# A change to a kernel

A Trainium2 kernel in Tile. Each change is traced through the code before it is run; then its result is given, and at the end why.

## The inputs

From the reference program:

~~~python
D_MODEL = 1024
BATCH = 1
SEQ = 512
DEPTH = 1
GRID_W = 64
CTX_LEN = 256
N_MOD = 6
EPS = 1e-6
NEG_INF = -1e30
D_MIX = D_MODEL
NA_HEAD_DIM = 64
D_NA = D_MIX // 2
NA_HEADS = D_NA // NA_HEAD_DIM
NA_WIN_H = 8
NA_WIN_W = 16
RPB_H = 2 * NA_WIN_H - 1
RPB_W = 2 * NA_WIN_W - 1
D_HY = D_MIX // 4
HY_ORDER = 2
HY_SHORT = 3
HY_EMB = 33
HY_FILT = 64
HY_FAST_DECAY = 0.3
HY_SLOW_DECAY = 1.5
HY_TARGET = 1e-2
D_CF = D_MIX - D_NA - D_HY
CF_KERNEL = 31
D_IN = 3 * D_NA + (HY_ORDER + 1) * D_HY + 2 * D_CF
N_EXPERTS = 16
EC_CAPACITY = 2
EXPERT_FF = 2 * D_MODEL
kernel_name = 'hybrid_na_hyena_conformer_ecmoe_dit'
~~~

The reference program's inputs, by name, type and shape:

~~~text
x: float32 [1, 512, 1024]
c: float32 [1, 1024]
ctx: float32 [1, 256, 1024]
c_ctx: float32 [1024]
w_mod: float32 [1, 1024, 6144]
b_mod: float32 [1, 6144]
norm1_g: float32 [1, 1024]
norm2_g: float32 [1, 1024]
w_in: float32 [1, 1024, 2816]
na_rpb: float32 [1, 8, 15, 31]
hy_short_w: float32 [1, 3, 768]
hy_short_b: float32 [1, 768]
hy_filt_w1: float32 [1, 33, 64]
hy_filt_b1: float32 [1, 64]
hy_filt_freq: float32 [1, 64]
hy_filt_w2: float32 [1, 64, 64]
hy_filt_b2: float32 [1, 64]
hy_filt_w3: float32 [1, 64, 1024]
hy_bias_d: float32 [1, 2, 256]
cf_dw_w: float32 [1, 31, 256]
cf_dw_b: float32 [1, 256]
cf_ln_g: float32 [1, 256]
cf_ln_b: float32 [1, 256]
w_out: float32 [1, 1024, 1024]
router_w: float32 [1, 1024, 16]
expert_w1: float32 [1, 16, 1024, 2048]
expert_w3: float32 [1, 16, 1024, 2048]
expert_w2: float32 [1, 16, 2048, 1024]
final_norm_g: float32 [1024]
~~~

## The kernel

This version passes the check below. Parts that the changes do not touch are left out, as marked.

~~~python
import math
from collections import deque
from contextlib import ExitStack
import concourse.bass as bass
import concourse.tile as tile
from concourse import mybir
from concourse._compat import with_exitstack
FT = mybir.dt.float32
FR = mybir.dt.float32r
I32 = mybir.dt.int32
U32 = mybir.dt.uint32
AF = mybir.ActivationFunctionType
OP = mybir.AluOpType
AX = mybir.AxisListType
PSUM = bass.MemoryType.PSUM
D = 1024
S = 512
NCTX = 256
E = 16
CAP = 64
FF = 2048
EPS = 1e-6
NU = 21
RPBW = 63
P1 = {}
_n = 0
for _name, _w in (("c", 8), ("cc", 8), ("n1", 8), ("n2", 8), ("sw", 18), ("sb", 6), ("cw", 62), ("cb", 2),
                  ("lg", 2), ("lb", 2), ("rw", 128), ("fw1", 64), ("fw2", 128), ("fb", 3)):
    P1[_name] = slice(_n, _n + _w)
    _n += _w
P1N = _n
C1 = {}
_n = 0
for _name, _w in (("id", 128), ("mask", 96)):
    C1[_name] = slice(_n, _n + _w)
    _n += _w
C1N = _n
KB = [0, 8, 24, 32]
TYPE = [0, 1, 1, 2]
OFF = [15, 7, -1]
@with_exitstack
def hybrid_kernel(ctx: ExitStack, tc: tile.TileContext, a, out: bass.AP):
    nc = tc.nc
    small = ctx.enter_context(tc.tile_pool(name="small", bufs=1))
    big = ctx.enter_context(tc.tile_pool(name="big", bufs=NU))
    work = ctx.enter_context(tc.tile_pool(name="work", bufs=9))
    psum = ctx.enter_context(tc.tile_pool(name="psum", bufs=2, space=PSUM))
    used = [0]
    ready = {}
    limit = [12]
    def U(name, dt=FT):
        used[0] += 1
        assert used[0] <= NU, name
        return big.tile([128, 2048], dt, name=name, tag="U")
    loads = deque()
    def pump(keep=0):
        while loads and loads[0] is not None and used[0] < NU - keep and len(ready) < limit[0]:
            loads.popleft()()
    def free(k=1, keep=0):
        used[0] -= k
        pump(keep)
    def free_only(k=1):
        used[0] -= k
    def psA(name="psA"):
        return psum.tile([128, 512], FT, name=name, tag="A", bufs=4)
    def psT(name="psT"):
        return psum.tile([128, 512], FT, name=name, tag="T", bufs=2)
    def psY(name="psY"):
        return psum.tile([128, 512], FT, name=name, tag="Y", bufs=2)
    def W(name="w", dt=FT):
        return work.tile([128, 514], dt, name=name, tag="w")[:, 0:512]
    mm = nc.tensor.matmul
    alt = [0]
    def copy(out_, in_):
        alt[0] ^= 1
        if alt[0]:
            nc.scalar.activation(out_, in_, AF.Copy)
        else:
            nc.vector.tensor_copy(out_, in_)
    p1 = small.tile([128, P1N], FT, name="p1")
    nc.scalar.dma_start(p1, a["p1"])
    c1 = small.tile([128, C1N], FT, name="c1")
    nc.scalar.dma_start(c1, a["c1"])
    ident = c1[:, C1["id"]]
    bmod = small.tile([32, 512], FT, name="bmod", tag="s2")
    nc.scalar.dma_start(bmod, a["bmod"])
    eps = small.tile([128, 1], FT, name="eps")
    nc.vector.memset(eps, EPS)
    ones = small.tile([128, 128], FT, name="ones")
    nc.vector.memset(ones, 1.0 / 256.0)
    g1bc = small.tile([128, D], FT, name="g1bc")
    A1 = small.tile([128, 2, 8], FT, name="A1")
    B1 = small.tile([128, 2, 8], FT, name="B1")
    A2 = small.tile([128, 8], FT, name="A2")
    B2 = small.tile([128, 8], FT, name="B2")
    rwA = small.tile([128, 8, 32], FT, name="rwA")
    nc.vector.memset(rwA, 0.0)
    rsum = small.tile([128, 16], FT, name="rsum")
# ... lines 99 to 102 left out
    rwB = small.tile([128, 16], FT, name="rwB")
    def small_t(name, n, dt=FT, bufs=4):
        return work.tile([128, n], dt, name=name, tag=name, bufs=bufs)
    def rsqrt_mean(dst, ss, n):
        v = small_t("rv", n)
        t = small_t("rt", n)
        y = small_t("ry", n, I32)
        nc.vector.tensor_scalar(v, ss, 1.0 / D, EPS, op0=OP.mult, op1=OP.add)
        nc.vector.tensor_scalar(y, v.bitcast(I32), -0.5, 1597463007.0, op0=OP.mult, op1=OP.add)
        nc.vector.tensor_scalar(v, v, -0.5, None, op0=OP.mult)
        yf = y.bitcast(FT)
        for i in range(3):
            if n == 1:
                nc.vector.scalar_tensor_tensor(t, yf, v, yf, op0=OP.mult, op1=OP.mult)
            else:
                nc.vector.tensor_mul(t, yf, yf)
                nc.vector.tensor_mul(t, t, v)
            nc.vector.scalar_tensor_tensor(dst if i == 2 else yf, t, 1.5, yf, op0=OP.add, op1=OP.mult)
    x = a["x"].rearrange("(b p) d -> p b d", p=128)
    def load(key, src, view=lambda t: t):
        def go():
            t = U("ld")
            nc.sync.dma_start(view(t), src)
            ready[key] = t
        loads.append(go)
    def take(key):
        while key not in ready:
            assert loads and used[0] < NU, key
            go = loads.popleft()
            if go is not None:
                go()
        return ready.pop(key)
    def load_x(tag, i):
        def go():
            t = U("ld")
            nc.sync.dma_start(t.rearrange("p (b d) -> p b d", b=2), x[:, 2 * i:2 * i + 2])
            ready[tag, i] = t
        loads.append(go)
    v512 = lambda t: t.rearrange("p (k n) -> p k n", n=512)
    def load_dz():
        t = U("ld")
        nc.sync.dma_start(t[0:33, 1024:1536], a["zt"])
        nc.sync.dma_start(t[0:1, 1536:2048], a["drow"])
        nc.sync.dma_start(t[:, :1024].rearrange("p (j n) -> p j n", n=256),
                          a["decay"].rearrange("(j p) n -> p j n", p=128))
        ready["dz"] = t
    loads.append(load_dz)
    load_x("x", 0)
    def load_w3():
        t = U("ld")
        nc.sync.dma_start(t[0:64, :1024], a["fw3"])
        nc.sync.dma_start(t[64:128, :1024], a["fw3"])
        ready["fw3"] = t
    loads.append(load_w3)
    load_x("x", 1)
    def load_wm(g, k):
        c0 = 512 * ADA_C0[g]
        if g < 2:
            load(("wm", g, k), a["w_mod"][k * 128:(k + 1) * 128, c0:c0 + 2048])
        else:
            load(("wm", g, k), a["w_mod"][k * 256:(k + 1) * 256, c0:c0 + 1024].rearrange("(k p) n -> p k n", p=128),
                 lambda t: t.rearrange("p (k n) -> p k n", n=1024))
    ADA_C0 = [0, 4, 8, 10]
    def load_win(c, u):
        n, c0 = CH[c]
        w_in = a["w_in"][:, c0:c0 + n]
        kk = 2048 // n
        load(("win", c, u), w_in[u * kk * 128:(u + 1) * kk * 128].rearrange("(k p) n -> p k n", p=128),
             lambda t: t.rearrange("p (k n) -> p k n", n=n))
    CH = {"cf": (512, 2304), "hy0": (512, 1536), "hy1": (256, 2048), "q": (512, 0), "k": (512, 512), "v": (512, 1024)}
    for k in range(8):
        load_wm(0, k)
        if k == 3:
            load("dft", a["dft"].rearrange("(j p) f -> p j f", p=128), v512)
    load_win("cf", 0)
    load_win("cf", 1)
    load_wm(1, 0)
    load_win("hy1", 0)
    for k in range(1, 8):
# ... lines 182 to 184 left out
        if k == 5:
            load("wf", a["wf"].rearrange("(j p) m f -> p j (m f)", p=128), lambda t: t.rearrange("p (j n) -> p j n", n=1024))
    load_win("hy0", 1)
    load("wi", a["wi"].rearrange("(j p) m t -> p j (m t)", p=128), v512)
    for k in range(4):
        load_wm(2, k)
    load("ctx", a["ctx"].rearrange("(j p) d -> p j d", p=128), lambda t: t.rearrange("p (k n) -> p k n", n=1024))
    for c in "qvk":
        if c != "q":
            loads.append(None)
        load_win(c, 0)
        load_win(c, 1)
    loads.append(None)
    for u in (1, 0):
        for n in range(2):
            load(("wo", n, u), a["w_out"][u * 512:(u + 1) * 512, n * 512:(n + 1) * 512].rearrange("(k p) n -> p k n", p=128),
                 v512)
            if u and not n:
                load_x("xr", 0)
                load_x("xr", 1)
    for e in range(E):
        for k in range(8):
            load(("w1", e, k), a["w1"][e, k * 128:(k + 1) * 128, :])
            load(("w3", e, k), a["w3"][e, k * 128:(k + 1) * 128, :])
        if e == 0:
            for k in range(4):
                load_wm(3, k)
        for j in range(8):
            load(("w2", e, j), a["w2"][e, j * 256:(j + 1) * 256].rearrange("(k p) n -> p k n", p=128),
                 lambda t: t.rearrange("p (k n) -> p k n", n=1024))
    def norm_rows(src, n, dst, ss, name):
        for i in range(n):
            nc.scalar.activation(dst[i], src[i], AF.Square, accum_out=ss[:, i:i + 1])
        rs = small.tile([128, n], FT, name=name)
        rsqrt_mean(rs, ss[:, :n], n)
        for i in range(n):
            nc.vector.tensor_scalar(dst[i], src[i], rs[:, i:i + 1], None, op0=OP.mult)
    xa = [take(("x", 0)), take(("x", 1))]
    ss = small.tile([128, 4], FT, name="ssx")
    xn = [U("xn0"), U("xn1")]
    pump(8)
    half = lambda t, i: t[:, i * D:(i + 1) * D]
    norm_rows([half(xa[b // 2], b % 2) for b in range(4)], 4, [half(xn[b // 2], b % 2) for b in range(4)], ss, "rsx")
    free_only(2)
    hr = [U("hr0"), U("hr1")]
    def transpose_rows(src, n, dst, ncol):
        for i in range(n):
            for k4 in range(2):
                p = psT("pT")
                for k in range(4):
                    nc.tensor.transpose(p[:, k * 128:(k + 1) * 128],
                                        src[i][:, (4 * k4 + k) * 128:(4 * k4 + k + 1) * 128], ident)
                copy(dst(k4, i), p.rearrange("p (k n) -> p k n", n=128) if n == 2 else
                     p.rearrange("p (k r c) -> p k r c", r=2, c=64))
    transpose_rows([half(xn[b // 2], b % 2) for b in range(4)], 4,
                   lambda k4, b: v512(hr[k4]).rearrange("p k (c r) -> p k r c", r=8)[:, :, 2 * b:2 * b + 2], 512)
    free_only(2)
    sc2 = small.tile([128, 2, 8], FT, name="sc2")
    nc.scalar.activation(sc2.rearrange("p v k -> p (v k)"), p1[:, 0:16], AF.Silu)
    SC = small.tile([128, 8, 32], FT, name="SC")
# ... lines 245 to 250 left out
    TWO_PI = 2 * math.pi
    C_HI = 6.28125
    C_MID = float(int((TWO_PI - C_HI) * 2 ** 21)) / 2 ** 21
    C_LO = TWO_PI - C_HI - C_MID
    MAGIC = 12582912.0
    def filt_layer(dst, w, rhs, b):
        m = dst.shape[0]
        ps = psA("pF")
# ... lines 259 to 302 left out
    K = []
# ... lines 304 to 317 left out
    def adaln(g):
        ncol, c0 = ADA[g]
        ps = psY("pM")
# ... lines 321 to 339 left out
        def bcast(dst, i, m):
            q = psY("pB")
            for j, r in enumerate(i):
                mm(q[m * j:m * j + m], ident[pr, r:r + 1].to_broadcast([32 * ncol, m]), row[pr], start=True, stop=True)
            copy(dst, q)
# ... lines 345 to 351 left out
        mT = work.tile([128, 4, 8], FT, name="mT", tag="mT", bufs=2)
# ... lines 353 to 355 left out
        def ab(dst, j, v, gain):
            d = dst.rearrange("p (j b) -> p j b", j=2)
            if gain is None:
                nc.vector.tensor_copy(d, m4[:, j:j + 2, v])
            else:
                nc.vector.scalar_tensor_tensor(d, m4[:, j:j + 2, v], 1.0, gain.rearrange("p (j b) -> p j b", j=2),
                                               op0=OP.add, op1=OP.mult)
# ... lines 363 to 370 left out
        else:
# ... lines 372 to 377 left out
            nc.vector.tensor_scalar(rwB, q[:, 0:16], -1.0, None, op0=OP.mult)
        yield
    ADA_KEEP = [6, 5, 5, 3]
    ADA = [(4, 0), (4, 4), (2, 8), (2, 10)]
    sm, df = filt_out()
    for _ in adaln(0):
        pass
    def modulate_split(src, n, v, name):
        nu = (8 * n) // 2048
        hi = [U(name + "h", FR) for _ in range(nu)]
        lo = [U(name + "l", FR) for _ in range(nu)]
        per = 2048 // n
        at = lambda t, k: t[k // per].rearrange("p (k n) -> p k n", n=n)[:, k % per]
        for k in range(8):
            nc.vector.tensor_scalar(src(k), src(k), A1[:, v, k:k + 1], B1[:, v, k:k + 1], op0=OP.mult, op1=OP.add)
            nc.scalar.activation(at(hi, k), src(k), AF.Copy)
            nc.vector.tensor_sub(at(lo, k), src(k), at(hi, k).bitcast(FT))
        return (lambda k: at(hi, k)), (lambda k: at(lo, k))
    hh, hl = modulate_split(lambda k: v512(hr[k // 4])[:, k % 4], 512, 0, "h")
    free_only(2)
    spectrum(sm, df)
    pump(6)
    def split(raw, keep):
        hi = U("wh", FR)
        lo = U("wl", FR)
        for i in range(4):
            s = slice(i * 512, (i + 1) * 512)
            nc.scalar.activation(hi[:, s], raw[:, s], AF.Copy)
            nc.gpsimd.tensor_sub(lo[:, s], raw[:, s], hi[:, s].bitcast(FT))
        free(1, keep)
        return hi, lo
    def mm3(ps, l, r, start, stop):
        mm(ps, l[0], r[0], start=start, stop=False)
        mm(ps, l[0], r[1], start=False, stop=False)
        mm(ps, l[1], r[0], start=False, stop=stop)
    mixh, mixl = {}, {}
    def mix_alloc(i):
        mixh[i] = U(f"mixh{i}", FR)
        mixl[i] = U(f"mixl{i}", FR)
    def mix_store(i, k, src):
        h = v512(mixh[i])[:, k]
        nc.scalar.activation(h, src, AF.Copy)
        nc.vector.tensor_sub(v512(mixl[i])[:, k], src, h.bitcast(FT))
    glu = U("glu")
    ycv = U("ycv")
    glt = [glu[:, i * 1024:i * 1024 + 542] for i in range(2)]
    yc = [v512(ycv)[:, i] for i in range(2)]
    tr = lambda t: t.rearrange("p (r c) -> p c r", r=8)
    cr = lambda t: t.rearrange("p (c r) -> p c r", r=8)
    for i in range(2):
        nc.vector.memset(glt[i][:, 0:15], 0.0)
        nc.vector.memset(glt[i][:, 527:542], 0.0)
    cw = p1[:, P1["cw"]].rearrange("p (i k) -> p i k", i=2)
    sig = {}
    def evac_cf(m, ps):
        if m >= 2:
            sig[m - 2] = W("sig")
            nc.scalar.activation(sig[m - 2], ps, AF.Sigmoid)
        else:
            nc.vector.tensor_mul(tr(glt[m][:, 15:527]), cr(ps), cr(sig[m]))
    def conv_cf():
        for i in range(2):
            nc.vector.tensor_scalar(yc[i], glt[i][:, 0:512], cw[:, i, 0:1],
                                    p1[:, P1["cb"].start + i:P1["cb"].start + i + 1], op0=OP.mult, op1=OP.add)
            for j in range(1, 31):
                nc.vector.scalar_tensor_tensor(yc[i], glt[i][:, j:j + 512], cw[:, i, j:j + 1], yc[i],
                                               op0=OP.mult, op1=OP.add)
                if j % 2 == 0:
                    yield
    def ln_cf():
        ps = psY("pL")
# ... lines 449 to 451 left out
        for i in range(2):
            nc.vector.tensor_sub(yc[i], yc[i], ps)
            sq.append(W("sq"))
            nc.scalar.activation(sq[i], yc[i], AF.Square)
        yield
        ps = psY("pL")
        for i in range(2):
# ... lines 459 to 461 left out
        nc.scalar.activation(sd, ps, AF.Sqrt, bias=eps)
# ... lines 463 to 473 left out
    def evac_hy(i, ps):
# ... lines 475 to 478 left out
        u = work.tile([128, 514], FT, name="u", tag="w")
# ... lines 480 to 487 left out
    def hyena():
# ... lines 489 to 492 left out
        for o in range(2):
# ... lines 494 to 511 left out
            Y = U("Y")
# ... lines 513 to 548 left out
    HALF = [slice(0, 64), slice(64, 128)]
    def evac_q(m, ps):
        if m % 2 == 0:
            Q.append(U("Q", FR))
        for s in range(2):
            r, o = HALF[s], HALF[1 - s]
            c = slice((2 * (m % 2) + s) * 512, (2 * (m % 2) + s + 1) * 512)
            nc.scalar.activation(Q[-1][r, c], ps[r], AF.Copy, scale=-0.125)
            nc.vector.scalar_tensor_tensor(Q[-1][o, c], ps[r], -0.125, Q[-1][r, c].bitcast(FT), op0=OP.mult, op1=OP.subtract)
    def dup_k(hi, lo, ps):
        for s in range(2):
            r, o = HALF[s], HALF[1 - s]
            nc.scalar.activation(hi[s][r], ps[r], AF.Copy)
            nc.scalar.activation(hi[s][o], ps[r], AF.Copy)
            nc.vector.tensor_sub(lo[r], ps[r], hi[s][r].bitcast(FT))
    def evac_k(m, ps):
        t = KK[m]
        dup_k([t[:, 0:512], t[:, 512:1024]], t[:, 1024:1536], ps)
    def evac_v(b, ps):
        if b == 0:
            kv["v"] = U("v")
        copy(v512(kv["v"])[:, b], ps)
    PKEEP = [11]
    PK = [2, 4, 2, 1]
    def project(c, ntile, evac, order=None, ctx_part=None, keep=0):
        n, _ = CH[c]
# ... lines 575 to 577 left out
        parts = []
# ... lines 579 to 603 left out
    def drive(main, *bg):
        bg = [b for b in bg if b is not None]
        for _ in main:
            for b in list(bg):
                if next(b, "end") == "end":
                    bg.remove(b)
        return bg
    def finish(*gens):
        for g in gens:
            for _ in g:
                pass
# ... lines 615 to 623 left out
    def ctx_prep():
# ... lines 625 to 628 left out
        ssc = small.tile([128, 2], FT, name="ssc")
# ... lines 630 to 642 left out
    finish(ctxp, hyg)
    def ctx_k(parts):
        ch, cl = kv["hc"]
        KK.extend([U("KK", FR) for _ in range(4)])
        kv["kcl"] = U("kcl", FR)[:, 0:1024].rearrange("p (m n) -> p m n", n=256)
        for m2 in range(2):
            ps = psA("pC").rearrange("p (m n) -> p m n", n=256)
            for mi in range(2):
# ... lines 651 to 656 left out
                dup_k([t[:, 1536:1792], t[:, 1792:2048]], kv["kcl"][:, m], ps[:, mi])
    def ctx_v(parts):
        ch, cl = kv["hc"]
        for j in range(2):
            ps = psA("pC")
            s = slice(j * 128, (j + 1) * 128)
            for kg in range(8):
                hi, lo = parts[kg // 4]
                mm3(ps, (ch(kg)[:, s], cl(kg)[:, s]), (hi[:, kg % 4], lo[:, kg % 4]), kg == 0, kg == 7)
                if kg == 3:
                    yield
            copy(vc[:, j], ps)
            yield
# ... lines 670 to 674 left out
    mask = c1[:, C1["mask"]].rearrange("p (t n) -> p t n", t=3)
    rp = a["rpb"]
    TM = {}
    def build_tm(hp):
        TM[hp] = U("tm").rearrange("p (n w) -> p n w", w=256)
        nc.gpsimd.memset(TM[hp][:, 6], 0.0)
        for s in range(2):
            g = W("g")[:, 0:8 * RPBW]
            src = bass.AP(tensor=rp.tensor, offset=rp.offset + (2 * hp + s) * 15 * RPBW,
                          ap=[[1, 16], [RPBW, 8], [1, 7 * RPBW + 48]])
            nc.gpsimd.dma_start(g[:, 0:7 * RPBW + 48], src)
            gv = g.rearrange("p (r w) -> p w r", w=RPBW)
            for t in range(3):
                nc.gpsimd.tensor_sub(TM[hp][:, 2 * t + s].rearrange("p (j r) -> p j r", r=8),
                                     mask[:, t, :, None].to_broadcast([128, 32, 8]),
                                     gv[:, 46 - OFF[t]:(14 - OFF[t] if OFF[t] < 15 else None):-1, ::-1])
    parts = []
    for u in range(2):
        parts.append([t.rearrange("p (k n) -> p k n", n=512) for t in split(take(("win", "k", u)), 5)])
    ctx_k(parts)
    free_only(2)
    build_tm(0)
    loads.popleft()
    pump()
    wov = {}
    def load_wo(n, u, keep):
        hi, lo = split(take(("wo", n, u)), keep)
        wov[n, u] = (v512(hi), v512(lo))
    pss = [psA("pP") for _ in range(4)]
    for u in range(2):
        for m in range(4):
            s = slice(m * 128, (m + 1) * 128)
            for k in range(4):
                hi, lo = parts[u]
                mm3(pss[m], (hi[:, k, s], lo[:, k, s]), (hh(4 * u + k), hl(4 * u + k)), u + k == 0, u + k == 4)
            if u:
                evac_k(m, pss[m])
        if u == 0:
            free_only(2)
            load_wo(0, 1, 2)
    free(6, 4)
    vodd = U("vodd")
    vv = v512(kv["v"])
    vo = v512(vodd)
    for i in range(3):
        nc.gpsimd.dma_start(vo[0:64, i], vv[64:128, i])
        nc.gpsimd.dma_start(vo[64:128, i], vv[0:64, i + 1])
    mix_alloc(0)
    def out_part(n):
        for b in range(4):
            ps = psA("pX")
            for k in range(4):
                mm3(ps, [v512(m[1])[:, k, 128 * b:128 * b + 128] for m in (mixh, mixl)],
                    [w[:, k] for w in wov[n, 1]], k == 0, k == 3)
                yield
            s = slice(n * 512, (n + 1) * 512)
            t = W("t")
            nc.vector.tensor_mul(t, ps, g1bc[:, s])
            nc.gpsimd.tensor_add(xblk(b)[:, s], xblk(b)[:, s], t)
    xblk = lambda b: xr[b // 2][:, (b % 2) * D:(b % 2 + 1) * D]
    tok = small.tile([128, 4], FT, name="tok")
    nc.gpsimd.iota(tok, pattern=[[128, 4]], base=0, channel_multiplier=1, allow_small_or_imprecise_dtypes=True)
    aff2 = small.tile([16, 256], FT, name="aff2")
    ssq = small.tile([128, 4, 2], FT, name="ssq")
    affT = small.tile([16, 512], FT, name="affT")
    rsT = small.tile([128, 4], FT, name="rsT")
    def scores(hp, b, s):
        r = HALF[s]
        qt, kk = Q[hp // 2], KK[hp]
        q0 = (2 * (hp % 2) + s) * 512 + 128 * b
        q = qt[:, q0:q0 + 128]
        k0 = 8 * KB[b]
        ps = psA("pS")
        mm(ps[:, 0:256], q, kk[:, s * 512 + k0:s * 512 + k0 + 256], start=True, stop=False)
        mm(ps[:, 0:256], q[r], kk[r, 1024 + k0:1024 + k0 + 256], start=False, stop=True)
        mm(ps[:, 256:512], q, kk[:, 1536 + 256 * s:1792 + 256 * s], start=True, stop=False)
        mm(ps[:, 256:512], q[r], kv["kcl"][r, hp], start=False, stop=True)
        p = W("P")
        i = 2 * TYPE[b] + s
        m2 = small_t("m2", 4, bufs=6)
        nc.vector.tensor_tensor_reduce(out=p.rearrange("p (a n) -> p a n", a=2), in0=ps.rearrange("p (a n) -> p a n", a=2),
                                       in1=TM[hp][:, i:7:6 - i], scale=1.0, scalar=3e38,
                                       op0=OP.add, op1=OP.min, accum_out=m2[:, 0:1])
        nc.scalar.activation(p, p, AF.Exp, scale=-1.0, bias=m2[:, 0:1], accum_out=m2[:, 1:2])
        nc.vector.reciprocal(m2[:, 2:3], m2[:, 1:2])
        nc.vector.tensor_scalar(p, p, m2[:, 2:3], None, op0=OP.mult)
        return p
    def ptrans(p):
        t = psT("pT")
        for i in range(4):
            nc.tensor.transpose(t[:, i * 128:(i + 1) * 128], p[:, i * 128:(i + 1) * 128], ident)
        pt = W("PT")
        copy(pt, t)
        return pt
    def av(b, hp, pts):
        ps = psY("pO")
        for i in range(4):
            for s in range(2):
                h = 2 * hp + s
                v = vblk(KB[b] + 16 * i) if i < 2 else vc[:, i - 2]
                mm(ps[64 * s:64 * s + 64, 0:128], v[:, 64 * h:64 * h + 64], pts[s][:, i * 128:(i + 1) * 128],
                   start=(i == 0), stop=(i == 3))
        h = tr(v512(mixh[0])[:, hp])[:, 16 * b:16 * b + 16]
        nc.scalar.activation(h, cr(ps[:, 0:128]), AF.Copy)
        nc.vector.tensor_sub(tr(v512(mixl[0])[:, hp])[:, 16 * b:16 * b + 16], cr(ps[:, 0:128]), h.bitcast(FT))
    def attention():
        ps = deque()
        pend = deque()
        steps = [(hp, b, s) for hp in range(4) for b in range(4) for s in range(2)]
        parts = [out_part(0), out_part(1)]
        build_tm(1)
        for i in range(len(steps) + 2):
            if i < len(steps):
                ps.append(scores(*steps[i]))
            if i < 16:
                next(parts[0])
            elif i < 32:
                next(parts[1])
            if i >= 2:
                hp, b, s = steps[i - 2]
                pend.append(ptrans(ps.popleft()))
                if s == 1:
                    av(b, hp, [pend.popleft(), pend.popleft()])
                    if b == 3:
                        free(2 + hp % 2, PK[hp])
                        if hp < 2:
                            build_tm(hp + 2)
                        if hp in (1, 2):
                            load_wo(hp - 1, 0, 2)
            if i == 15:
                finish(parts[0])
                free_only(2)
                load_wo(1, 1, 2)
        finish(parts[1])
        free(4, 2)
    def out_proj(n, b):
        ps = psA("pX")
        for k in range(4):
            mm3(ps, [v512(m[0])[:, k, 128 * b:128 * b + 128] for m in (mixh, mixl)],
                [w[:, k] for w in wov[n, 0]], k == 0, k == 3)
            yield
        s = slice(n * 512, (n + 1) * 512)
        t = W("t")
        nc.vector.tensor_mul(t, ps, g1bc[:, s])
        nc.vector.tensor_add(xblk(b)[:, s], xblk(b)[:, s], t)
        nc.scalar.activation(t, xblk(b)[:, s], AF.Square, accum_out=ssq[:, b, n:n + 1])
    xTr = {}
    def x_rows(b, k4):
        p = psT("pT")
        for k in range(4):
            nc.tensor.transpose(p[:, k * 128:(k + 1) * 128], xblk(b)[:, (4 * k4 + k) * 128:(4 * k4 + k + 1) * 128], ident)
        xTr[b, k4] = W("xT")
        copy(xTr[b, k4], p)
    def route(b):
        s1 = small_t("s1", 1)
        nc.vector.tensor_add(s1, ssq[:, b, 0:1], ssq[:, b, 1:2])
        rs = rsT[:, b:b + 1]
        rsqrt_mean(rs, s1, 1)
        x_rows(b, 1)
        yield
        pl = psY("pR")
        for k4 in range(2):
            for k in range(4):
                mm(pl[32 * k:32 * k + 32, 0:128], rwA[:, 4 * k4 + k], xTr[b, k4][:, k * 128:(k + 1) * 128],
                   start=(k4 == 0), stop=(k4 == 1))
        lt = W("lt")[:, 0:128]
        nc.scalar.activation(lt, pl[:, 0:128], AF.Copy)
        yield
        p2 = psY("pR")
        mm(p2[:, 0:16], lt, rsum, start=True, stop=True)
        lg = small_t("lg", 16)
        nc.vector.scalar_tensor_tensor(lg, p2[:, 0:16], rs, rwB, op0=OP.mult, op1=OP.add)
        mx = small_t("mx", 1)
        nc.vector.tensor_reduce(out=mx, in_=lg, axis=AX.X, op=OP.min)
        ex = small_t("ex", 16)
        sm_ = small_t("sme", 2)
        nc.scalar.activation(ex, lg, AF.Exp, scale=-1.0, bias=mx, accum_out=sm_[:, 0:1])
        nc.vector.reciprocal(sm_[:, 1:2], sm_[:, 0:1])
        nc.vector.tensor_scalar(ex, ex, sm_[:, 1:2], None, op0=OP.mult)
        yield
        p3 = psY("pR")
        nc.tensor.transpose(p3[0:16, 0:128], ex, ident)
        nc.vector.tensor_copy(affT[:, 128 * b:128 * b + 128], p3[0:16, 0:128])
    def modulate2(dst, src, k):
        alt[0] ^= 1
        if alt[0]:
            nc.scalar.activation(dst, src, AF.Identity, scale=A2[:, k:k + 1], bias=B2[:, k:k + 1])
        else:
            nc.vector.tensor_scalar(dst, src, A2[:, k:k + 1], B2[:, k:k + 1], op0=OP.mult, op1=OP.add)
    vals = small.tile([16, 2, CAP], FT, name="vals")
    idxf = small.tile([16, 2, CAP], FT, name="idxf")
    lv = [small.tile([16, CAP], FT, name=f"lv{i}") for i in range(2)]
    li = [small.tile([16, CAP], U32, name=f"li{i}") for i in range(2)]
    lf = [small.tile([16, CAP], FT, name=f"lf{i}") for i in range(2)]
    def best(i, t0, t1):
        src, nxt = affT[:, t0:t1], aff2[0:16, 0:t1 - t0]
        todo = None
        for r in range(CAP // 8):
            s = slice(8 * r, 8 * r + 8)
            nc.vector.max(lv[i][:, s], src)
            if todo is not None:
                nc.vector.max_index(*todo)
            todo = (li[i][:, s], lv[i][:, s], src)
            if r < CAP // 8 - 1:
                nc.vector.match_replace(out=nxt, in_to_replace=lv[i][:, s], in_values=src, imm_value=-1.0)
            src, nxt = nxt, src
        nc.vector.max_index(*todo)
        nc.vector.tensor_scalar(lf[i], li[i], float(t0), None, op0=OP.add)
    xr = [take(("xr", 0)), take(("xr", 1))]
    attention()
    free(4, 1)
    limit[0] = 99
    pump(1)
    def steps(g, at):
        for i, _ in enumerate(g):
            for other in at.get(i, ()):
                next(other, None)
    def one(f, *args):
        f(*args)
        yield
    PE = {mybir.EngineType.PE}
    first = [out_proj(n, b) for b in range(2) for n in range(2)]
    for g in first:
        for _ in range(3):
            next(g)
    rt = [route(b) for b in range(4)]
    left = lambda b: one(x_rows, b, 0)
    with tc.manual_schedule(engines={mybir.EngineType.PE}):
        finish(*first)
        steps(out_proj(0, 2), {1: [left(0)], 2: [rt[0]], 3: [left(1)]})
        steps(out_proj(1, 2), {0: [rt[1]], 1: [rt[0]], 2: [rt[1]], 3: [rt[0]]})
        steps(out_proj(0, 3), {0: [rt[1]], 1: [rt[0]], 2: [rt[1], left(2)]})
        steps(out_proj(1, 3), {0: [left(3)], 1: [rt[2]], 2: [rt[2]]})
        next(rt[3])
        finish(rt[2], rt[3])
    free(6, 1)
    best(0, 0, 256)
    best(1, 256, 512)
    sel = small.tile([16, CAP], FT, name="sel")
    bc = lambda t: t[:, None, :].to_broadcast([16, 2, CAP])
    rv = lambda t: t[:, ::-1]
    nc.vector.tensor_tensor(sel, lv[0], rv(lv[1]), op=OP.is_ge)
    nc.vector.tensor_sub(lf[0], lf[0], rv(lf[1]))
    nc.vector.tensor_mul(sel, sel, lf[0])
    nc.vector.tensor_tensor(idxf, bc(sel), rv(lf[1])[:, None, :].to_broadcast([16, 2, CAP]), op=OP.add)
    nc.vector.tensor_tensor(vals, bc(lv[0]), rv(lv[1])[:, None, :].to_broadcast([16, 2, CAP]), op=OP.max)
    pi = psY("pI")
    nc.tensor.transpose(pi[:, 0:16], idxf.rearrange("e a b -> e (a b)"), ident[0:16, 0:16])
    nc.tensor.transpose(pi[:, 16:32], vals.rearrange("e a b -> e (a b)"), ident[0:16, 0:16])
    ig = small.tile([128, 32], FT, name="ig")
    nc.vector.tensor_copy(ig, pi[:, 0:32])
    def gather(i):
        pb = psY("pB")
        for s in range(2):
            mm(pb[:, 64 * s:64 * s + 64], ident[0:16, 2 * i + s:2 * i + s + 1].to_broadcast([16, 128]), idxf[:, 0],
               start=True, stop=True)
        g = W("ohg")
        for b in range(4):
            nc.vector.tensor_scalar(g[:, 128 * b:128 * b + 128], pb[:, 0:128], tok[:, b:b + 1], rsT[:, b:b + 1],
                                    op0=OP.is_equal, op1=OP.mult)
        yield
        for k4 in range(2):
            p = psT("pT")
            for k in range(4):
                for b in range(4):
                    mm(p[:, k * 128:(k + 1) * 128], xblk(b)[:, (4 * k4 + k) * 128:(4 * k4 + k + 1) * 128],
                       g[:, b * 128:(b + 1) * 128], start=(b == 0), stop=(b == 3))
                modulate2(xT[:, 4 * k4 + k], p[:, k * 128:(k + 1) * 128], 4 * k4 + k)
                yield
    def scatter(e, yg, oh):
        for c in range(4):
            for h in range(2):
                pr = slice(64 * h, 64 * h + 64)
                ps = psT("pZ")
                mm(ps, oh[pr, 128 * c:128 * c + 128], yg[pr], start=True, stop=True)
                s = slice(512 * h, 512 * h + 512)
                nc.vector.tensor_add(ablk(c)[:, s], (ablk if e else xblk)(c)[:, s], ps)
    iota, g2h = g1bc[:, 0:512], g1bc[:, 512:1024]
    nc.gpsimd.iota(iota, pattern=[[1, 512]], base=0, channel_multiplier=0, allow_small_or_imprecise_dtypes=True)
    xhU = U("xh")
    xT = half(xhU, 0).rearrange("p (k n) -> p k n", k=8)
    hT = half(xhU, 1).rearrange("p (f n) -> p f n", f=16)
    first = gather(0)
    next(first)
    nc.gpsimd.dma_start(p1[0:8, 0:128], a["fng"].rearrange("(r p) -> r p", p=128))
    prev = None
    acc = []
    ablk = lambda b: half(acc[b // 2], b % 2)
    def base(c, h):
        mm(z[c][h], ident, ablk(c)[:, 512 * h:512 * h + 512], start=True, stop=False)
    for e in range(E):
        if e == E - 1:
            ctx.enter_context(tc.manual_schedule(engines={mybir.EngineType.PE}))
        cs = slice(64 * (e % 2), 64 * (e % 2) + 64)
        last = e == E - 1
        oh = W("oh", FR if last else FT)
        nc.vector.tensor_scalar(oh, iota, ig[:, e:e + 1], None, op0=OP.is_equal)
        pa = [psA("pa") for _ in range(4)]
        for k in range(8):
            if e == 0:
                next(first)
            w1, w3 = take(("w1", e, k)), take(("w3", e, k))
            for f in range(4):
                s = slice(512 * f, 512 * f + 512)
                mm(pa[f][0:64], xT[:, k, cs], w1[:, s], start=(k == 0), stop=(k == 7))
                mm(pa[f][64:128], xT[:, k, cs], w3[:, s], start=(k == 0), stop=(k == 7))
            free(2, 2 if e == 1 and k < 2 else 0)
            if k == 1 and prev is not None:
                if e == 1:
                    acc = [U("acc0"), U("acc1")]
                scatter(*prev)
            if last and k == 6:
                for h in range(2):
                    p = psT("pB")
                    for r in range(4):
                        mm(p[:, 128 * r:128 * r + 128], ident[0:8, 4 * h + r:4 * h + r + 1].to_broadcast([8, 128]),
                           p1[0:8, 0:128], start=True, stop=True)
                    copy(fg[:, 512 * h:512 * h + 512], p)
            if last and k == 4:
                fg = half(U("fg"), 0)
        au = [W("au") for _ in range(4)]
        for f in range(4):
            copy(au[f], pa[f])
        if e % 2 == 1 and e + 1 < E:
            finish(gather(e // 2 + 1))
            if e + 3 == E:
                free_only(2)
        if last:
            z = [[psA("z"), psA("z")] for c in range(2)]
        for f in range(4):
# ... lines 1005 to 1010 left out
            sl = work.tile([128, 4, 64], FT, name="sl", tag="sl", bufs=2)
            nc.scalar.activation(sl, pv[:, :, 0], AF.Silu)
            nc.vector.tensor_mul(hT[:, 4 * f:4 * f + 4], sl, pv[:, :, 1])
        if last:
            z += [[psT("z"), psT("z")]]
        py = psY("py")
        for j in range(8):
            w2 = take(("w2", e, j))
            for i in range(2):
                f = 2 * j + i
                for h in range(2):
                    mm(py[64 * h:64 * h + 64], hT[:, f], w2[:, i * 1024 + 512 * h:i * 1024 + 512 * h + 512],
                       start=(f == 0), stop=(f == 15))
            free(1, 0)
            if last and j in (2, 5):
                base(2, j // 3)
        if e == 0:
            for _ in adaln(3):
# ... lines 1029 to 1035 left out
    for h in range(2):
        r, o, cs = HALF[h], HALF[1 - h], slice(512 * h, 512 * h + 512)
        copy(ys[r, cs], yg[r])
        nc.vector.tensor_sub(ys[o, cs], yg[r], ys[r, cs].bitcast(FT))
    z.append([psY("z"), psY("z")])
    for h in range(2):
        base(3, h)
    for c in range(4):
        o = half(U("o"), 0)
        s2 = small_t("s2", 2)
        for h in range(2):
            mm(z[c][h], oh[:, 128 * c:128 * c + 128], ys[:, 512 * h:512 * h + 512], start=False, stop=True)
            nc.scalar.activation(o[:, 512 * h:512 * h + 512], z[c][h], AF.Square, accum_out=s2[:, h:h + 1])
        s1 = small_t("s1", 1)
        nc.vector.tensor_add(s1, s2[:, 0:1], s2[:, 1:2])
        sd, v, r0, t, rs = (small_t(i, 1) for i in ("rv", "rt", "mx", "rv", "r1"))
        nc.scalar.activation(sd, s1, AF.Sqrt, scale=1.0 / D, bias=eps)
        nc.vector.tensor_scalar(v, s1, -0.5 / D, -0.5 * EPS, op0=OP.mult, op1=OP.add)
        nc.vector.reciprocal(r0, sd)
        nc.vector.scalar_tensor_tensor(t, r0, v, r0, op0=OP.mult, op1=OP.mult)
        nc.vector.scalar_tensor_tensor(rs, t, 1.5, r0, op0=OP.add, op1=OP.mult)
        for h in range(2):
            s = slice(512 * h, 512 * h + 512)
            nc.vector.scalar_tensor_tensor(o[:, s], z[c][h], rs, fg[:, s], op0=OP.mult, op1=OP.mult)
            nc.sync.dma_start(out[128 * c:128 * c + 128, s], o[:, s])
def _constants():
    import numpy as np
    f32 = np.float32
    f = np.concatenate([np.arange(256), 511 - np.arange(256)])
    th = lambda t2: np.pi * (((2 * f[:, None] + 1) * t2[None, :]) % 4096) / 2048.0
    sg = np.where(f % 2 == 0, 1.0, -1.0)[:, None]
    j2 = 2 * np.arange(512)
    tp = np.concatenate([np.arange(0, 512, 2), np.arange(1, 512, 2)])
    dft = np.concatenate([np.cos(th(j2)).T[tp, :256], (sg * np.sin(th(j2))).T[tp, :256]], axis=1)
    h2 = 2 * np.arange(256) + 1
    wp = np.cos(th(h2)) + sg * np.sin(th(h2))
    wm = np.cos(th(h2)) - sg * np.sin(th(h2))
    wf = np.stack([wp.T, wm.T], axis=1)
    wi = np.stack([wp, wm], axis=1) / 1024.0
    pos = np.arange(512, dtype=f32)[:, None]
    t = pos / f32(511)
    fb = np.linspace(1e-4, 15, 16, dtype=f32)[None, :]
    ang = (fb * f32(2.0 * math.pi) * pos / f32(512)).astype(f32)
    z = np.concatenate([t, np.cos(ang), -np.sin(ang)], axis=-1).astype(f32)
    rate = np.abs(np.linspace(math.log(1e-2) / 1.5, math.log(1e-2) / 0.3, 256, dtype=f32))
    decay = np.exp((-t * rate).astype(f32))
    c1 = np.zeros((128, C1N), f32)
    c1[:, C1["id"]] = np.eye(128)
    mask = np.zeros((128, 3, 32))
    for ty, b in enumerate((0, 1, 3)):
        for p in range(128):
            col = 16 * b + p // 8
            lo = min(max(col - 8, 0), 48)
            key = KB[b] + np.arange(32)
            mask[p, ty] = np.where((key >= lo) & (key < lo + 16), 0.0, 1e30)
    c1[:, C1["mask"]] = mask.reshape(128, -1)
    return {k: np.ascontiguousarray(v.astype(f32)) for k, v in
            dict(dft=dft, wf=wf, wi=wi, zt=z[tp].T, decay=decay[tp], c1=c1).items()}
def _layout(i):
    import numpy as np
    f32 = np.float32
    p1 = np.zeros((128, P1N), f32)
    cols = lambda v: v.reshape(-1, 128).T
    p1[:, P1["c"]] = cols(i["c"][0])
    p1[:, P1["cc"]] = cols(i["c_ctx"])
    p1[:, P1["n1"]] = cols(i["norm1_g"][0])
    p1[:, P1["n2"]] = cols(i["norm2_g"][0])
    p1[:, P1["sw"]] = i["hy_short_w"][0].reshape(3, 6, 128).transpose(2, 1, 0).reshape(128, 18)
    p1[:, P1["sb"]] = cols(i["hy_short_b"][0])
    p1[:, P1["cw"]] = i["cf_dw_w"][0].reshape(31, 2, 128).transpose(2, 1, 0).reshape(128, 62)
    p1[:, P1["cb"]] = cols(i["cf_dw_b"][0])
    p1[:, P1["lg"]] = cols(i["cf_ln_g"][0])
    p1[:, P1["lb"]] = cols(i["cf_ln_b"][0])
    p1[:, P1["rw"]] = i["router_w"][0].reshape(8, 128, 16).transpose(1, 0, 2).reshape(128, 128)
    p1[:33, P1["fw1"]] = i["hy_filt_w1"][0]
    p1[:64, P1["fw2"]] = np.concatenate([i["hy_filt_w2"][0]] * 2, axis=1)
    p1[:, P1["fb"]] = np.concatenate(
        [np.stack([i["hy_filt_b1"][0], i["hy_filt_freq"][0], i["hy_filt_b2"][0]], axis=1)] * 2, axis=0)
    bmod = np.zeros((32, 512), f32)
    bmod[:12] = i["b_mod"][0].reshape(12, 512)
    rpb = np.zeros((8, 15, RPBW), f32)
    rpb[:, :, 16:47] = i["na_rpb"][0]
    rpb = rpb[:, ::-1, ::-1]
    return dict(x=i["x"][0], ctx=i["ctx"][0], p1=p1, bmod=bmod, drow=i["hy_bias_d"][0].reshape(1, 512),
                fw3=i["hy_filt_w3"][0], rpb=rpb, w_mod=i["w_mod"][0], w_in=i["w_in"][0], w_out=i["w_out"][0],
                w1=i["expert_w1"][0], w3=i["expert_w3"][0], w2=i["expert_w2"][0], fng=i["final_norm_g"])
_OUTS = [((512, 1024), 'float32')]
def kernel(**inputs):
# ... lines 1124 to 1132 left out
    for name, v in host.items():
        v = _np.ascontiguousarray(v)
        arrays[f"in_{name}_dram"] = v
        args[name] = nc.dram_tensor(f"in_{name}_dram", v.shape, _mybir.dt.from_np(v.dtype), kind="ExternalInput").ap()
    shape, dtype = _OUTS[0]
    o = nc.dram_tensor("out_0_dram", shape, _mybir.dt.from_np(_np.dtype(dtype)), kind="ExternalOutput").ap()
    with _tile.TileContext(nc, schedule_with_timeline_sim=True) as tc:
        hybrid_kernel(tc, args, o)
    r = _run(nc, [arrays], core_ids=[0])
    return r.results[0]["out_0_dram"].reshape(1, 512, 1024)
~~~

## The check

Each version is built for the chip and then run in the instruction-level simulator with its race detector on. The run must end, and the outputs must be finite and agree with the reference within bounds. A version can fail by a data race, a semaphore race, a deadlock, NaN or inf, wrong values, a read of memory that it has not written, or a refusal by the build. The simulator fills memory that was never written with NaN and refuses most reads of bytes that still belong to an earlier tile. Tile gives a tile its slot at its first write; tiles of one tag take their slots in the order in which the code first writes them, while other ready work may be reordered; a deadlock over slots is found when the kernel is built.

## Change 1, to the kernel above

~~~diff
--- before.py
+++ after.py
@@ -805,8 +805,10 @@
                 finish(parts[0])
                 free_only(2)
                 load_wo(1, 1, 2)
-        finish(parts[1])
-        free(4, 2)
+            if i == 31:
+                finish(parts[1])
+                free(4, 2)
+            yield
     def out_proj(n, b):
         ps = psA("pX")
         for k in range(4):
@@ -881,10 +883,10 @@
         nc.vector.max_index(*todo)
         nc.vector.tensor_scalar(lf[i], li[i], float(t0), None, op0=OP.add)
     xr = [take(("xr", 0)), take(("xr", 1))]
-    attention()
-    free(4, 1)
     limit[0] = 99
-    pump(1)
+    att = attention()
+    for _ in range(30):
+        next(att)
     def steps(g, at):
         for i, _ in enumerate(g):
             for other in at.get(i, ()):
@@ -893,19 +895,29 @@
         f(*args)
         yield
     PE = {mybir.EngineType.PE}
-    first = [out_proj(n, b) for b in range(2) for n in range(2)]
-    for g in first:
-        for _ in range(3):
-            next(g)
     rt = [route(b) for b in range(4)]
     left = lambda b: one(x_rows, b, 0)
+    go = lambda *g: [next(i, None) for i in g]
+    finish(out_proj(0, 0))
+    go(att)
+    finish(out_proj(1, 0))
+    go(att, left(0), rt[0])
+    finish(out_proj(0, 1))
+    go(att, rt[0])
+    finish(out_proj(1, 1))
+    go(att, rt[0], left(1), rt[1])
+    free(4, 1)
+    last = [out_proj(n, b) for b in (2, 3) for n in (0, 1)]
+    for g in last:
+        go(g, g, g)
     with tc.manual_schedule(engines={mybir.EngineType.PE}):
-        finish(*first)
-        steps(out_proj(0, 2), {1: [left(0)], 2: [rt[0]], 3: [left(1)]})
-        steps(out_proj(1, 2), {0: [rt[1]], 1: [rt[0]], 2: [rt[1]], 3: [rt[0]]})
-        steps(out_proj(0, 3), {0: [rt[1]], 1: [rt[0]], 2: [rt[1], left(2)]})
-        steps(out_proj(1, 3), {0: [left(3)], 1: [rt[2]], 2: [rt[2]]})
-        next(rt[3])
+        go(rt[1])
+        finish(last[0], rt[0], last[1])
+        go(rt[1])
+        finish(last[2], rt[1])
+        go(left(2), rt[2])
+        finish(last[3])
+        go(rt[2], left(3), rt[3])
         finish(rt[2], rt[3])
     free(6, 1)
     best(0, 0, 256)
~~~

### Trace

1. The diff, hunk by hunk.
 - `attention`: `finish(parts[1]); free(4, 2)` moves under `if i == 31`, and a `yield` ends every trip. This touches the U count and the loads pumped into tag U.
 - Before the loop: `limit[0] = 99` now comes before the attention, `free(4, 1)` moves later, `pump(1)` goes, and `att` is advanced 30 times.
 - Projection and routing: `out_proj(0, 0)`, `(1, 0)`, `(0, 1)` and `(1, 1)` are traced between the last four trips of `att`. `left` and `rt` are interleaved, and `last` holds the four projections of b = 2, 3. This touches PSUM tags A, T and Y, tag `w`, `mixh[0]`/`mixl[0]`, `xr`, `ssq` and `xTr`.

2. Trip count of `att`. `steps` has 4*4*2 = 32 entries and the loop runs i = 0..33. Thirty `next` calls cover i = 0..29. Four `go(att...)` calls cover 30, 31, 32 and 33. The generator then rests on its last `yield`, with nothing after it. No trip is lost.

3. `parts[1]`. It is advanced at i = 16..31, which is 16 calls against its 4*4 yields, and `finish` at i = 31 emits the tail of b = 3. Its b = 0 evacuation comes on the fifth call (i = 20) and its b = 1 evacuation on the ninth (i = 24). Both precede `out_proj(1, 0)` and `out_proj(1, 1)`, so `ssq` for those blocks squares the full sum. That ordering is sound.

4. U slots. Does freeing earlier break `used[0] <= NU`? At i = 31 the four tiles counted are the two of `wov[1, 1]` and the pair of `mixh[1]`/`mixl[1]`, all last read by `next(parts[1])` in the same trip. Pumping stops at 21 - 2 = 19. At i = 33, `free(3, 1)` gives back `Q`, `KK` and `TM`, last read by `scores` at i = 31. The later `free(4, 1)` follows the last `av`. With keep values of 2, 4 and 2, the splits at i = 15, 17 and 25 peak at 21 at most. The larger `limit` adds nothing there, because slots rather than twelve ready tiles bound the pump. The count closes.

5. Tag `w`, nine slots. After i = 29 two P tiles are pending. At i = 30 P30 and PT28 join while P28 dies. At i = 31 `av` releases PT28 and PT29, leaving P30 and P31, and `left(0)` and `rt[0]` add two xT tiles. `out_proj(0, 1)` adds a transient `t`, making five. At i = 32 PT30 replaces P30, and `lt` comes after the xT pair's last reads. The peak stays below nine.

6. PSUM. Tag A has four banks. `out_part` holds one from i = 28 to 31, `scores` uses one at a time, and each finished `out_proj` uses one. The four `last` generators then open one each, after all of those are evacuated. Each accumulation group has its own bank, so no `first_mm` clears another group's bits, the hazard the Trainium skill's PSUM page describes. T and Y tiles are copied out in the same stage that fills them, within two slots each.

7. Routing order. `rt[0]` needs `ssq[:, 0, 0:2]`, and both projections of b = 0 are finished before its first stage. `left(0)` precedes its second stage. `rt[1]` starts after both b = 1 projections and after `left(1)`. Inside the block, `rt[2]` starts after `last[0]` and `last[1]`, and `rt[3]` after `last[2]` and `last[3]`. All four `left` calls occur before the matmuls that read `xTr[b, 0]`. `last` is rebound by `last = e == E - 1` only after its use.

8. Now the source of the moved reads. Who has written `mixh[0]` when `out_proj(0, 0)` reads it? After i = 29 the last step handled is 27, which is hp = 3, b = 1, s = 1. For `mixh[0]` slice k = 3, only `av(0, 3, ...)` and `av(1, 3, ...)` have been traced. `av(2, 3, ...)` comes at i = 31 and `av(3, 3, ...)` at i = 33.

9. Are attention block b and projection block b the same columns? `av` writes
 `tr(v512(mixh[0])[:, hp])[:, 16 * b:16 * b + 16]`
 with `tr = lambda t: t.rearrange("p (r c) -> p c r", r=8)`. The 512 columns are r*64 + c with r = 0..7 and c = 0..63. Block b fills c = 16b..16b+15 for all eight r. For b = 0 the columns are 0..15, 64..79, ..., 448..463. For b = 1 they are 16..31, 80..95 and so on.

10. `out_proj` reads `v512(m[0])[:, k, 128 * b:128 * b + 128]`. For b = 0 that is columns 0..127, meaning r = 0, 1 and every c from 0 to 63. At k = 3, columns 32..63 and 96..127 belong to attention blocks 2 and 3. Half of the 128 columns are unwritten when `out_proj(0, 0)` is traced.

11. Could the mask show another mapping? `_constants` sets `col = 16 * b + p // 8`, and the normalised rows are stored through `"p k (c r) -> p k r c"` at `[:, :, 2 * b:2 * b + 2]`. So a 128-row block of x is two grid rows, while an attention block is sixteen grid columns. The blocks are transverse, and every projection block needs all four attention blocks.

12. Does any earlier line fill those bytes? `mix_alloc(0)` only names the tiles with `U(...)`. Columns of `v512(mixh[0])[:, 3]` are written only by `av` with hp = 3 in the printed lines, and `mixh[1]`, read by `out_part`, is another tile. Lines left out in `hyena`, `ln_cf` and similar helpers precede `mix_alloc(0)`, so they do not fill this tile.

13. Can scheduling repair the order? Tile derives dependencies from the order of tracing. The later `av(2, 3)` write becomes a write-after-read behind the projection's matmul, so the wait runs in the wrong direction. The read of unwritten columns occurs on every schedule. It makes no cycle, because attention's remaining steps need nothing that the projection withholds. It is not a race either, since the accesses are ordered.

14. The other early projections. `out_proj(1, 0)` is traced after i = 30 and lacks the same c = 32..63. `out_proj(0, 1)`, after i = 31, lacks c = 48..63, as does `out_proj(1, 1)` after i = 32. The `last` group comes after i = 33 and is complete.

15. What the read meets. `mixh[0]` and `mixl[0]` lie in two of the 21 U slots, which earlier tiles of 2048 columns have used many times. The unwritten bytes therefore still belong to an earlier tile (or are NaN fill), and the simulator refuses such a read at the k = 3 matmul. Wrong values in x would follow only if it did not.

16. Weighing. Generator counts, slots, PSUM banks and routing order all hold. One certain fault remains and is met first: `out_proj(0, 0)` contracts over `mixh[0]`/`mixl[0]` at k = 3 before attention blocks 2 and 3 of hp = 3 write grid columns 32..63. The expected failure is a read of memory not yet written for this tile.

Verdict before the run: it reads memory that it has not written, or goes out of bounds (chance of passing: 3 in 100).

### Result

The version read memory that it had not written, or went out of bounds.

~~~text
RuntimeError: Attempt to read data for sbuf tensor mixh0_1874 (id: 195) accessed memory that's potentially conflicting with
  - wl_1577 (line 54, id: 179)
~~~

## Trying a fix

Steps 8, 10 and 15 found it. The tensor line's mixh0_1874, id 195, is the `mixh[0]` tile that the projection reads; the other line's wl_1577, line 54, id 179, is the earlier `split` tile still holding its unwritten k = 3 bytes.

~~~diff
--- before.py
+++ after.py
@@ -899,12 +899,13 @@
     left = lambda b: one(x_rows, b, 0)
     go = lambda *g: [next(i, None) for i in g]
-    finish(out_proj(0, 0))
-    go(att)
-    finish(out_proj(1, 0))
-    go(att, left(0), rt[0])
-    finish(out_proj(0, 1))
-    go(att, rt[0])
-    finish(out_proj(1, 1))
-    go(att, rt[0], left(1), rt[1])
+    early = [out_proj(n, b) for b in range(2) for n in range(2)]
+    for g in early:
+        go(g, g, g, att)
+    finish(early[0], early[1])
+    go(left(0), rt[0])
+    finish(early[2])
+    go(rt[0])
+    finish(early[3])
+    go(rt[0], left(1), rt[1])
     free(4, 1)
     last = [out_proj(n, b) for b in (2, 3) for n in (0, 1)]
~~~

Each early projection now runs only k = 0..2 between attention trips; those slices are complete after i = 25. The k = 3 reads follow i = 33. The new risk is PSUM tag A: after i = 30 the open banks are `out_part` and two projections, and `scores` 31 takes the fourth. Both leave before the last two projections need banks. Tag U is unchanged, and tag `w` stays small. A second, hidden fault is possible but unlikely. Chance of passing: 87 in 100.

The patched version passed the check.

The run confirms that the message is gone with correct outputs, for the patch as a whole; the patched version was not run on a chip. The fault is cured: every k = 3 read now follows i = 33. No added order is needless there, since each projection block needs all four attention blocks. Given up are the overlap of the four k = 3 groups, their evacuations and the first routing stages of block 0 with attention's last trips.

## Why change 1 failed

The deciding rule comes from the code and the message: a read traced before its write gets no wait for it. Before the change, `attention()` had ended before any `out_proj` read, which protected the crosswise indexing in `av` and `out_proj`. That indexing is not wrong alone. A chip (not run) would multiply leftover weight data into x, so it is harmed too.

The trace in hindsight. The verdict before the run was right. Steps 8 to 10 decided it, and step 13 rightly noted that tracing order fixes the dependency. The result settles step 15's alternative between leftover bytes and NaN fill in favour of leftover bytes. Step 4's peak of 21 and its claim that slots bound the pump rest on a slot total that left-out lines feed; both runs reached the simulator, so no slot deadlock stopped either build. The patched version passed with the same tag U counts and with three k steps of each early projection still between attention's trips. Step 6 is wrong that each accumulation group has its own bank. `scores` puts two groups one after the other in one bank, and `av` and `route` put groups on different partitions of one bank. They are safe for another reason: the first group in `scores` is finished before the second one starts, and the groups of `av` and `route` lie in different 32-partition quadrants.

To carry over. When a consumer is moved in among a producer's steps, map both block indices to actual columns: equal block numbers under different `rearrange` orders can make each consumer block need every producer block.
